# A change to a kernel

A Trainium2 kernel in Tile for eight cores. Each change is traced through the code before it is run; then its result is given, and at the end why.

## The inputs

From the reference program:

~~~python
D_MODEL = 1024
BATCH = 1
SEQ = 256
DEPTH = 2
N_HEADS = 16
HEAD_DIM = D_MODEL // N_HEADS
N_KV_GROUPS = 4
HEADS_PER_GROUP = N_HEADS // N_KV_GROUPS
N_BRANCH = 3
CMP_LEN = 32
CMP_STRIDE = 16
CMP_HIDDEN = 4 * HEAD_DIM
SLC_LEN = 64
SLC_TOP_N = 16
WINDOW = 512
Q_BLOCK = 64
D_FF = 2816
CONV_WIDTH = 3
RMS_EPS = 1e-6
NEG_INF = -1e30
FORCE_SCORE = 1e30
kernel_name = "yoco_shortconv_nsa_macaron_trunk"
_drawn_inputs = setup_float32
def setup_float32(seed: int = 0) -> dict:
    key = jax.random.key(0)
    ks = jax.random.split(key, 20)
    f32 = jnp.float32
    D = D_MODEL
    n_a = DEPTH // 2
    n_b = DEPTH - n_a
    kv_cols = N_BRANCH * 2 * N_KV_GROUPS * HEAD_DIM
    def dense(k, shape, fan_in):
        return jax.random.normal(k, shape, f32) * fan_in ** -0.5
    def small(k, shape, s):
        return jax.random.normal(k, shape, f32) * s
    return {
        "x": jax.random.normal(ks[0], (BATCH, SEQ, D), f32),
        "c": jax.random.normal(ks[1], (BATCH, D), f32),
        "ada_w": dense(ks[2], (DEPTH, D, 9 * D), D),
        "ada_b": small(ks[3], (DEPTH, 9 * D), 0.01),
        "norm_g": 1.0 + small(ks[4], (DEPTH, 3, 2, D), 0.05),
        "ffn_w_in": dense(ks[5], (DEPTH, 2, D, 2 * D_FF), D),
        "ffn_w_out": dense(ks[6], (DEPTH, 2, D_FF, D), D_FF),
        "a_w_in": dense(ks[7], (n_a, D, 3 * D), D),
        "a_conv": dense(ks[8], (n_a, CONV_WIDTH, D), CONV_WIDTH),
        "a_w_out": dense(ks[9], (n_a, D, D), D),
        "kv_norm_g": 1.0 + small(ks[10], (D,), 0.05),
        "kv_ada_w": dense(ks[11], (D, 2 * D), D),
        "kv_ada_b": small(ks[12], (2 * D,), 0.01),
        "kv_w": dense(ks[13], (D, kv_cols), D),
        "cmp_pos": small(ks[14], (2, CMP_LEN, HEAD_DIM), 0.1),
        "cmp_w1": dense(ks[15], (2, CMP_LEN * HEAD_DIM, CMP_HIDDEN), CMP_LEN * HEAD_DIM),
        "cmp_w2": dense(ks[16], (2, CMP_HIDDEN, HEAD_DIM), CMP_HIDDEN),
        "b_w_in": dense(ks[17], (n_b, D, N_HEADS * HEAD_DIM + N_BRANCH * N_HEADS), D),
        "b_w_out": dense(ks[18], (n_b, N_HEADS * HEAD_DIM, D), N_HEADS * HEAD_DIM),
    }
def setup_float32(seed=0):
    import zlib
    import numpy as np
    out = dict(_drawn_inputs(seed))
    spreads = {}
    factors = {'ada_b': 2.838, 'kv_norm_g': 3.079, 'kv_ada_b': 8.0, 'cmp_pos': 9.158}
    for name, (base, spread) in spreads.items():
        noise = np.random.default_rng([zlib.crc32(name.encode()), seed]).standard_normal(out[name].shape)
        drawn = base * np.exp(spread * noise) if base else spread * noise
        out[name] = jnp.asarray(drawn.astype(out[name].dtype))
    for name, factor in factors.items():
        out[name] = (out[name] * factor).astype(out[name].dtype)
    return out
def setup_inputs():
    return {k: jnp.asarray(v).astype(jnp.bfloat16) for k, v in setup_float32(0).items()}
~~~

## The kernel

This version passes the check below. Parts that the changes do not touch are left out, as marked.

~~~python
import math
import concourse.bass as bass
from concourse import mybir
BF = mybir.dt.bfloat16
F32 = mybir.dt.float32
ALU = mybir.AluOpType
ACT = mybir.ActivationFunctionType
AX = mybir.AxisListType
GROUPS = [list(range(8))]
W8 = ("core_a", "core_b", "hbm")
D = 1024
NEG = -1e30
# ... lines 13 to 24 left out
class K:
# ... lines 26 to 28 left out
        self.ins = {k: full(v) for k, v in ins.items()}
        self.out = full(outs[0])
    def t(self, shape, dt, name, pool=None):
        return (pool or self.cp).tile(shape, dt, name=name)
    def ps(self, tag, shape, dt=F32):
        return self.pp[tag].tile(shape, dt, name="ps_" + tag)
    def load(self, out, in_):
        return self.nc.sync.dma_start(out=out, in_=in_)
    def exchange(self, dst, src, pace=0, **pat):
        cc = self.cc
        sem = self.sems.pop(0)
        inc = cc.remote_dma_broadcast_einops(dst, src, remote_sem=sem, **pat)
        if pace and self.queue:
            self.pump(pace, self.nc.gpsimd.nop())
        cc.wait_inc(sem, inc, acquire=[dst])
    def buffers(self):
# ... lines 45 to 48 left out
        self.mkr = self.t([128, 8, 2], F32, "mk_rcv")
        self.cr = self.t([128, 8, 16], BF, "c_rcv")
        every = self.yr[0] + self.yr[1] + self.hr[0] + self.hr[1] + self.kr + list(self.mr.values()) + [self.mkr, self.cr]
        full = lambda v: v[tuple(slice(None) for _ in v.shape)]
        return [full(v) for v in every]
    def sigmoid(self, out, z, scale=1.0):
        nc = self.nc
        nc.vector.tensor_scalar_max(out, z, -40.0 / scale)
        nc.scalar.activation(out, out, ACT.Exp, scale=-scale)
        nc.scalar.activation(out, out, ACT.Ln, bias=1.0)
        return nc.scalar.activation(out, out, ACT.Exp, scale=-1.0)
    def rsqrt(self, y, ss):
        self.nc.scalar.activation(y, ss, ACT.Ln, scale=1.0 / D, bias=self.eps[:])
        self.nc.scalar.activation(y, y, ACT.Exp, scale=-0.5)
    def load_vecs(self):
        nc, ins = self.nc, self.ins
# ... lines 65 to 68 left out
        self.load(v1[0:8, :], rows(ins["c"], "b"))
        self.load(v1[8:104, :], ins["norm_g"].rearrange("l s j (c q) -> (l s j c) q", q=128))
        self.load(v2[0:72, :], rows(ins["ada_b"][0:1], "b"))
        self.v = (v1, v2, v3)
    def load_late_vecs(self):
        ins, v3 = self.ins, self.v[2]
        rows = lambda ap, n: ap.rearrange(n + " (c q) -> (" + n + " c) q", q=128)
        self.q(0.1, v3[0:72, :], rows(ins["ada_b"][1:2], "b"))
        self.q(0.1, v3[72:80, :], ins["kv_norm_g"].rearrange("(c q) -> c q", q=128))
        self.q(0.1, v3[80:96, :], ins["kv_ada_b"].rearrange("(c q) -> c q", q=128))
        self.q(0.1, v3[96:99, :], ins["a_conv"][0])
        self.q(0.1, v3[99:115, :], ins["cmp_pos"].rearrange("k (j l) d -> (k j) (l d)", l=2))
    def consts(self):
        nc = self.nc
        ident = self.t([128, 128], BF, "ident")
        nc.gpsimd.memset(ident[:], 0.0)
        nc.gpsimd.affine_select(out=ident[:], in_=ident[:], compare_op=ALU.not_equal, fill=1.0, base=0, pattern=[[-1, 128]], channel_multiplier=1)
        self.ident = ident
        self.eps = self.t([128, 1], F32, "eps")
        nc.vector.memset(self.eps[:], EPS)
        self.ones = self.t([128, 128], BF, "ones")
# ... lines 90 to 95 stand in the diff
        nc = self.nc
        mask = self.t([128, 128], BF, "mask")
        nc.gpsimd.memset(mask[:], 0.0)
        nc.gpsimd.affine_select(out=mask[:], in_=mask[:], compare_op=ALU.is_ge, fill=NEG, base=0, pattern=[[-1, 128]], channel_multiplier=1)
        self.mask = mask
        self.cmask = []
        for a in range(2):
            m = self.t([128, 16], BF, f"cmask{a}")
# ... lines 104 to 109 stand in the diff
        it = self.t([128, 544], F32, "iota")
        nc.gpsimd.iota(it[:, 0:256], pattern=[[1, 256]], base=0, channel_multiplier=0, allow_small_or_imprecise_dtypes=True)
# ... lines 112 to 117 stand in the diff
        nc.vector.tensor_copy(own[:], slope[:, bass.ds(self.pid_v * 2, 2)])
        hi = self.t([128, 2], BF, "slope_hi")
        nc.vector.tensor_copy(hi[:], own[:])
        lo = self.t([128, 2], BF, "slope_lo")
        nc.vector.tensor_tensor(lo[:], own[:], hi[:], ALU.subtract)
        self.qa, self.ka = [], []
        for j in range(2):
            q = self.t([128, 256], BF, f"qa{j}")
            k = self.t([128, 528], BF, f"ka{j}")
            nc.gpsimd.memset(q[:], 0.0)
            nc.gpsimd.memset(k[:], 0.0)
            r = 64 if j == 0 else 0
            for off, s in ((0, hi), (32, lo)):
                nc.vector.tensor_copy(q[r + off:r + off + 1, :], s[r + off:r + off + 1, j:j + 1].to_broadcast([1, 256]))
# ... lines 132 to 137 stand in the diff
        while self.queue and us > 0:
            t, out, in_ = self.queue.pop(0)
            i = self.load(out, in_)
            if after is not None:
                self.tc.add_manual_dep(i.ins, after.ins.name, mybir.DependencyInfo(mybir.DependencyClass.Sync, mybir.DependencyReason.DATA), reason="load pacing")
            us -= t
    def load_ada(self, layer, sub):
        w = self.ap_.tile([128, 8, 384], BF, name="ada_w")
        src = self.ins["ada_w"][layer].rearrange("(k p) f -> p k f", p=128)
        for k in range(0, 8, 4):
            self.q(1.2, w[:, k:k + 4], src[:, k:k + 4, bass.ds(self.pid_s * 384 + sub * 3072, 384)])
        self.ada_w[layer, sub] = w
    def load_ffn(self, layer, i):
        nc, ins = self.nc, self.ins
        w = self.t([128, 8, 2, 352], BF, f"win{layer}{i}")
        src = ins["ffn_w_in"][layer, i].rearrange("(k p) f -> p k f", p=128)
# ... lines 154 to 156 left out
        wo = self.t([128, 3, D], BF, f"wout{layer}{i}")
        self.q(0.8, wo[:, 0, :], ins["ffn_w_out"][layer, i, 0:128])
        self.q(0.8, wo[:, 1, :], ins["ffn_w_out"][layer, i, 128:256])
        self.q(0.7, wo[0:96, 2, :], ins["ffn_w_out"][layer, i, 256:352])
        return w, wo
    def load_conv(self):
        ins = self.ins
        w = self.t([128, 8, 3, 128], BF, "wconv")
        src = ins["a_w_in"][0].rearrange("(k p) f -> p k f", p=128)
# ... lines 166 to 168 left out
        wo = self.t([128, 1, D], BF, "wconvo")
        self.q(0.8, wo[:, 0, :], ins["a_w_out"][0])
        return w, wo
    def load_kv(self):
        ins = self.ins
        wa = self.t([128, 8, 256], BF, "kvada")
        for k in range(0, 8, 4):
            self.q(0.8, wa[:, k:k + 4], ins["kv_ada_w"].rearrange("(k p) f -> p k f", p=128)[:, k:k + 4])
        src = ins["kv_w"].rearrange("(k p) f -> p k f", p=128)
        g = (self.pid_s // 2) * 64
        wk = self.t([128, 8, 2, 64], BF, "wk")
        wv = self.t([128, 8, 2, 64], BF, "wv")
        wc = self.t([128, 8, 64], BF, "wc")
        self.kvq = []
        self.kvq.append((0.8, wc[:], src[:, :, bass.ds(g + (self.pid_s % 2) * 256, 64)]))
        for b in range(2):
            self.kvq.append((0.8, wk[:, :, b, :], src[:, :, bass.ds(g + (b + 1) * 512, 64)]))
            self.kvq.append((0.8, wv[:, :, b, :], src[:, :, bass.ds(g + (b + 1) * 512 + 256, 64)]))
        w1 = self.t([128, 16, 256], BF, "cmpw1")
        for j in range(0, 16, 4):
            self.kvq.append((0.8, w1[:, j:j + 4], ins["cmp_w1"][0].rearrange("(j p) h -> p j h", p=128)[:, j:j + 4]))
        w2 = self.t([128, 2, 64], BF, "cmpw2")
        self.kvq.append((0.2, w2[:], ins["cmp_w2"][0].rearrange("(j p) h -> p j h", p=128)))
        return wa, wk, wv, wc, w1, w2
    def load_nsa(self):
        ins = self.ins
        src = ins["b_w_in"][0].rearrange("(k p) f -> p k f", p=128)
# ... lines 196 to 200 left out
        wo = self.t([128, 1, D], BF, "wnsao")
        self.q(0.8, wo[:, 0, :], ins["b_w_out"][0])
        return wq, wga, wo
    def start_late(self):
        self.vt3 = self.vec(2, 115)
    def matvec(self, w, n):
        p = self.ps("sm", [128, n])
        for i in range(n):
# ... lines 209 to 278 stand in the diff
            for c in range(8):
                nc.tensor.transpose(p[:, c, :], xn[:, c * 128:(c + 1) * 128], self.ident[:])
            h = self.t([128, 8, 128], BF, f"xh{a}")
            nc.vector.tensor_copy(h[:, 0:4], p[:, 0:4])
            nc.scalar.copy(h[:, 4:8], p[:, 4:8])
            self.xh.append(h)
            yield
        p = self.ps("b2", [128, 8, 32], BF)
        for c in range(8):
            nc.tensor.transpose(p[:, c, :], self.xo[:, c * 128:(c + 1) * 128], self.ident[0:32, 0:32])
        self.x = []
        for a in range(2):
            x = self.xp[a].tile([128, 8, 16], F32, name=f"x{a}")
            nc.vector.tensor_copy(x[:], p[:, :, 16 * a:16 * a + 16])
            self.x.append(x)
    def start_h(self, a, A, B):
        nc = self.nc
        h = self.hp.tile([128, 8, 128], BF, name="h0")
        for c in (0, 2, 1, 4, 3, 6, 5, 7):
            if c % 2 and c < 7:
                nc.scalar.activation(h[:, c, :], self.xh[a][:, c, :], ACT.Identity, scale=A[:, c:c + 1], bias=B[:, c:c + 1])
            else:
                nc.vector.tensor_scalar(h[:, c, :], self.xh[a][:, c, :], A[:, c:c + 1], B[:, c:c + 1], ALU.mult, ALU.add)
        return lambda k: h[:, k, :]
# ... lines 303 to 335 stand in the diff
        nc = self.nc
        def mm(p, j):
            for k in range(8):
                nc.tensor.matmul(p, w[0][:, k, j, :], h(k), start=(k == 0), stop=(k == 7))
# ... lines 340 to 372 stand in the diff
        o = 128 * a
        if a == 0:
            self.vtok = self.t([128, 2, 2, 64], BF, "vtok")
            self.kvc = self.t([128, 256], BF, "kvc")
            self.wkd = self.t([128, 8, 2, 2, 64], BF, "wkd")
            self.wcd = self.t([128, 8, 2, 64], BF, "wcd")
# ... lines 379 to 385 stand in the diff
        for b in range(2):
            for k in range(8):
                nc.tensor.matmul(pk[:, b, :], self.wkd[:, k, b].rearrange("p j d -> p (j d)"), h(k), start=(k == 0), stop=(k == 7))
# ... lines 389 to 400 stand in the diff
        else:
            nc.vector.tensor_copy(self.kvc[64:128, 127:255], pc[64:128])
    def kv_cmp(self):
        nc = self.nc
        wa, wk, wv, wc, w1, w2 = self.w_kv
        pos = self.t([128, 16], BF, "posb")
        nc.vector.tensor_copy(pos[:], self.vt3[:, 99:115])
        pb = self.ps("sm", [128, 2])
        for m in range(2):
            for j in range(16):
                nc.tensor.matmul(pb[:, m:m + 1], w1[:, j, m * 128:(m + 1) * 128], pos[:, j:j + 1], start=(j == 0), stop=(j == 15))
        bias = self.t([128, 2], F32, "cmpb")
        nc.vector.tensor_copy(bias[:], pb[:])
        ph = self.ps("sm", [128, 2, 16])
# ... lines 415 to 419 left out
        for m in range(2):
            nc.vector.tensor_scalar_add(x[:, m, 0:15], ph[:, m, 0:15], bias[:, m:m + 1])
        x2 = self.t([128, 2, 16], F32, "cmp_x2")
        nc.vector.tensor_tensor(x2[:], x[:], x[:], ALU.mult)
        nc.vector.tensor_scalar(x2[:], x2[:], 0.044715, 1.0, ALU.mult, ALU.add)
        nc.vector.tensor_tensor(x2[:], x2[:], x[:], ALU.mult)
        s = self.t([128, 2, 16], F32, "cmp_s")
        self.sigmoid(s[:], x2[:], scale=2.0 * math.sqrt(2.0 / math.pi))
        hid = self.t([128, 2, 16], BF, "cmp_h")
        nc.vector.tensor_tensor(hid[:], s[:], x[:], ALU.mult)
# ... lines 430 to 432 left out
        po = self.ps("sm", [128, 16])
        for m in range(2):
            nc.tensor.matmul(po[:], w2d[:, m].rearrange("p j d -> p (j d)"), hid[:, m, :], start=(m == 0), stop=(m == 1))
# ... lines 436 to 443 stand in the diff
            s = slice(64 * j, 64 * j + 64)
            nc.vector.tensor_copy(self.ka[j][s, 512:528], two[s, 0, :])
        pv = self.ps("sm", [16, 64], BF)
        nc.tensor.transpose(pv[:], two[0:64, 1, :], self.ident[0:64, 0:64])
        self.vcmp = self.t([16, 64], BF, "vcmp")
        nc.vector.tensor_copy(self.vcmp[:], pv[:])
    def front_nsa(self, a, h, w, res):
        nc = self.nc
        wq, wga, wo = w
        o = 128 * a
        n = a + 1
        nk = 128 * n
# ... lines 456 to 525 stand in the diff
        def mm(f):
            y = self.ps(f"y{f}", [128, 512])
            for i in range(n):
                hh, kk = hid[i]
                nc.tensor.matmul(y[:], hh, wo[0:kk, i, f * 512:(f + 1) * 512], start=(i == 0), stop=(i == n - 1))
            return y
        y = mm(0)
        nc.vector.tensor_copy(snd[:, 0, 0:256], y[:, 0:256])
        nc.scalar.copy(snd[:, 0, 256:512], y[:, 256:512])
        y = mm(1)
        nc.vector.tensor_copy(snd[:, 1, 0:256], y[:, 0:256])
        nc.scalar.copy(snd[:, 1, 256:512], y[:, 256:512])
# ... lines 538 to 557 stand in the diff
    def residual(self, a, gate):
        nc = self.nc
        r = self.reduce(a)
        sq = self.wp.tile([128, 8, 16], BF, name="y_sq")
        nc.scalar.activation(sq[:], r[:], ACT.Square)
# ... lines 563 to 583 stand in the diff
            res.append(self.send_mod(self.kr[a], xk, stats, mkv[1], False))
    def next_h(self, a):
        self.hr[a].reverse()
        return self.hr[a][0]
    def send_mod(self, every, xa, stats, B, paced):
        nc = self.nc
        nc.vector.tensor_tensor(xa[:], xa[:], stats, ALU.mult)
        h = self.sp.tile([128, 8, 16], BF, name="h_snd")
        nc.vector.tensor_tensor(h[:], xa[:], self.colb(B), ALU.add)
        self.exchange(every[:].rearrange("p r c t -> p r (c t)"), h[:].rearrange("p c t -> p (c t)"), paced * self.budget, repeat="R p f -> S p R f")
        return lambda k: every[:, :, k, :]
    def finish(self, a):
        nc = self.nc
        xb = self.sp.tile([128, 8, 16], BF, name="h_snd")
# ... lines 598 to 603 stand in the diff
            nc.vector.tensor_copy(xr[:, c, :].rearrange("p (r t) -> p r t", r=8), every[:, :, c, :])
            nc.tensor.transpose(p[:, c, :], xr[:, c, :], self.ident[:])
        o = self.wp.tile([128, 8, 128], BF, name="x_out")
        nc.vector.tensor_copy(o[:, 0:4], p[:, 0:4])
        nc.scalar.copy(o[:, 4:8], p[:, 4:8])
        nc.sync.dma_start(out=self.out[0, a * 128:(a + 1) * 128, :], in_=o[:].rearrange("p c q -> p (c q)"))
    def front(self, i, a, h):
# ... lines 611 to 639 stand in the diff
        nc.scalar.preload_act_table_set("natural_log_exp_and_others")
        self.pid_s = nc.sync.partition_id()
# ... lines 642 to 648 stand in the diff
        w00 = self.load_ffn(0, 0)
        for _ in range(4):
# ... lines 651 to 657 left out
        self.w_kv = self.load_kv()
# ... lines 659 to 665 left out
        self.stages = [
# ... lines 667 to 670 left out
            (1, 1, self.front_nsa, wn),
# ... lines 672 to 721 stand in the diff
    with tc.tile_pool(name="cp", bufs=1) as cp, tc.tile_pool(name="ap", bufs=2) as ap_, tc.tile_pool(name="wp", bufs=2) as wp, \
            tc.tile_pool(name="sp", bufs=3) as sp, tc.tile_pool(name="hp", bufs=2) as hp, \
            tc.tile_pool(name="xp0", bufs=2) as xp0, tc.tile_pool(name="xp1", bufs=2) as xp1, \
            tc.tile_pool(name="ps_b", bufs=1, space=PS) as pb, tc.tile_pool(name="ps_s", bufs=2, space=PS) as psm:
        k.cp, k.ap_, k.wp, k.sp, k.hp, k.xp = cp, ap_, wp, sp, hp, (xp0, xp1)
        k.pp = {"b0": pb, "b1": pb, "b2": pb, "b3": pb, "y0": pb, "y1": pb, "sm": psm}
        k.run()
~~~

## The check

Each version is built for the chip and then run in the instruction-level simulator with its race detector on. The run must end, and the outputs must be finite and agree with the reference within bounds. A version can fail by a data race, a semaphore race, a deadlock, NaN or inf, wrong values, a read of memory that it has not written, or a refusal by the build. The simulator fills memory that was never written with NaN and refuses most reads of bytes that still belong to an earlier tile. Tile gives a tile its slot at its first write; tiles of one tag take their slots in the order in which the code first writes them, while other ready work may be reordered; a deadlock over slots is found when the kernel is built. The race detector takes semaphore waits and drains, with what follows from them, as order. Queue order serves between TensorE's matmuls and transposes, except in the row-tile case below; on another engine it does not order a compute instruction's write after an earlier compute instruction's read, whatever the distance. It also counts as data races, when nothing orders them, two engines on one PSUM bank and 32-partition quadrant, reads included; two matmuls from different row tiles of one tiling mode into one bank and quadrant; and two Pool instructions in which different Q7 cores both read or both write the same 16 partitions, the cores being counted from each operand's start partition. A wait on an engine's compute instruction covers its earlier compute instructions. Most reads of SBUF or PSUM bytes last written under another tensor's name are refused, padding included.

## Change 1, to the kernel above

~~~diff
--- before.py
+++ after.py
@@ -90,6 +90,8 @@
         nc.vector.memset(self.ones[:], 1.0)
         selr = self.t([128, 16], F32, "selr")
         nc.vector.reduce_sum(selr[:], ident[:].rearrange("p (r j) -> p j r", j=16), axis=AX.X)
+        self.identf = self.t([6, 6], F32, "identf")
+        nc.vector.tensor_copy(self.identf[:], ident[0:6, 0:6])
         self.sel = self.t([128, 16], BF, "sel")
         nc.vector.tensor_copy(self.sel[:], selr[:])
     def late_consts(self):
@@ -104,6 +106,7 @@
             nc.gpsimd.memset(m[:], 0.0)
             nc.gpsimd.affine_select(out=m[:], in_=m[:], compare_op=ALU.is_ge, fill=NEG, base=a * 128 - 31, pattern=[[-16, 16]], channel_multiplier=1)
             self.cmask.append(m)
+        yield
         self.valid = self.t([128, 1], F32, "valid")
         nc.gpsimd.memset(self.valid[:], 1.0)
         nc.gpsimd.affine_select(out=self.valid[:], in_=self.valid[:], compare_op=ALU.is_ge, fill=0.0, base=-31, pattern=[[0, 1]], channel_multiplier=1)
@@ -112,6 +115,7 @@
         nc.gpsimd.iota(it[:, 256:512], pattern=[[1, 256]], base=0, channel_multiplier=0, allow_small_or_imprecise_dtypes=True)
         nc.gpsimd.iota(it[:, 512:528], pattern=[[16, 16]], base=31, channel_multiplier=0, allow_small_or_imprecise_dtypes=True)
         nc.gpsimd.iota(it[:, 528:544], pattern=[[1, 16]], base=1, channel_multiplier=0, allow_small_or_imprecise_dtypes=True)
+        yield
         slope = self.t([128, 16], F32, "slope")
         nc.scalar.activation(slope[:], it[:, 528:544], ACT.Exp, scale=-0.5 * math.log(2.0))
         own = self.t([128, 2], F32, "slope_own")
@@ -132,6 +136,7 @@
                 nc.vector.tensor_copy(k[r + off:r + off + 1, :], it[r + off:r + off + 1, 0:528])
             self.qa.append(q)
             self.ka.append(k)
+            yield
     def q(self, us, out, in_):
         self.queue.append((us, out, in_))
     def pump(self, us, after=None):
@@ -209,70 +214,70 @@
             for k in range(8):
                 self.nc.tensor.matmul(p[:, i:i + 1], w[:, k, i * 128:(i + 1) * 128], self.sc[:, k:k + 1], start=(k == 0), stop=(k == 7))
         return p
-    def mods(self, layer, sub):
-        nc = self.nc
-        w = self.ada_w[layer, sub]
-        p = self.matvec(w, 3)
-        first = (layer, sub) == (0, 0)
+    def mods(self, layer, sub, pace=0):
+        nc = self.nc
+        V = nc.vector
+        kv = (layer, sub) == (1, 0)
+        p = self.matvec(self.ada_w[layer, sub], 3)
         mine = self.t([128, 3], F32, f"modm{layer}{sub}")
-        nc.vector.tensor_copy(mine[:], p[:])
+        V.tensor_copy(mine[:], p[:])
         every = self.mr[layer, sub]
-        self.exchange(every[:], mine[:], 7.0 if first else 0, repeat="R p f -> S p R f")
-        if first:
-            self.vt2 = self.vec(1, 72)
+        self.exchange(every[:], mine[:], 0 if kv else pace, repeat="R p f -> S p R f")
+        if kv:
+            p = self.matvec(self.w_kv[0], 2)
+            mine = self.t([128, 2], F32, "modmk")
+            V.tensor_copy(mine[:], p[:])
+            self.exchange(self.mkr[:], mine[:], pace, repeat="R p f -> S p R f")
+        yield
         m = self.t([128, 24], F32, f"mod{layer}{sub}")
         bias = (self.vt2 if layer == 0 else self.vt3)[:, sub * 24:sub * 24 + 24]
-        nc.vector.tensor_tensor(m[:], every[:].rearrange("p r f -> p (r f)"), bias, ALU.add)
+        V.tensor_tensor(m[:], every[:].rearrange("p r f -> p (r f)"), bias, ALU.add)
         gi = 8 + ((layer * 3 + sub) * 2) * 8
         A = self.t([128, 8], F32, f"modA{layer}{sub}")
-        nc.vector.scalar_tensor_tensor(A[:], m[:, 8:16], 1.0, self.vt1[:, gi:gi + 8], ALU.add, ALU.mult)
+        V.scalar_tensor_tensor(A[:], m[:, 8:16], 1.0, self.vt1[:, gi:gi + 8], ALU.add, ALU.mult)
         gt = self.t([128, 8], F32, f"modG{layer}{sub}")
-        nc.vector.scalar_tensor_tensor(gt[:], m[:, 16:24], 1.0 if sub == 1 else 0.5, self.vt1[:, gi + 8:gi + 16], ALU.mult, ALU.mult)
-        return A, m[:, 0:8], gt
-    def mods_kv(self):
-        nc = self.nc
-        p = self.matvec(self.w_kv[0], 2)
-        mine = self.t([128, 2], F32, "modmk")
-        nc.vector.tensor_copy(mine[:], p[:])
-        every = self.mkr
-        self.exchange(every[:], mine[:], repeat="R p f -> S p R f")
-        m = self.t([128, 16], F32, "modk")
-        nc.vector.tensor_tensor(m[:], every[:].rearrange("p r f -> p (r f)"), self.vt3[:, 80:96], ALU.add)
-        A = self.t([128, 8], F32, "modAk")
-        nc.vector.scalar_tensor_tensor(A[:], m[:, 8:16], 1.0, self.vt3[:, 72:80], ALU.add, ALU.mult)
-        return A, m[:, 0:8]
+        V.scalar_tensor_tensor(gt[:], m[:, 16:24], 1.0 if sub == 1 else 0.5, self.vt1[:, gi + 8:gi + 16], ALU.mult, ALU.mult)
+        self.M[layer, sub] = A, m[:, 0:8], gt
+        if kv:
+            m = self.t([128, 16], F32, "modk")
+            V.tensor_tensor(m[:], self.mkr[:].rearrange("p r f -> p (r f)"), self.vt3[:, 80:96], ALU.add)
+            A = self.t([128, 8], F32, "modAk")
+            V.scalar_tensor_tensor(A[:], m[:, 8:16], 1.0, self.vt3[:, 72:80], ALU.add, ALU.mult)
+            self.mkv = A, m[:, 0:8]
+        yield
     def vec(self, i, n):
         p = self.ps("sm", [128, 128], BF)
         self.nc.tensor.transpose(p[:, 0:n], self.v[i][0:n, :], self.ident[0:n, 0:n])
         o = self.t([128, 128], F32, f"vt{i + 1}")
         self.nc.vector.tensor_copy(o[:, 0:n], p[:, 0:n])
         return o
-    def start_vecs(self):
-        nc = self.nc
-        self.vt1 = self.vec(0, 104)
+    def start_c(self):
         s = self.t([128, 8], F32, "cs")
         self.sigmoid(s[:], self.vt1[:, 0:8])
         self.sc = self.t([128, 8], BF, "sc")
-        nc.vector.tensor_tensor(self.sc[:], s[:], self.vt1[:, 0:8], ALU.mult)
+        self.nc.vector.tensor_tensor(self.sc[:], s[:], self.vt1[:, 0:8], ALU.mult)
     def start_x(self):
         nc = self.nc
-        xf = self.t([128, 2, D], BF, "xf")
+        xf = [self.t([128, D], BF, f"xf{a}") for a in range(2)]
         xo = self.t([32, D], BF, "xo")
         pid = nc.scalar.partition_id()
         for a in range(2):
-            nc.scalar.dma_start(out=xf[:, a], in_=self.ins["x"][0, a * 128:a * 128 + 128])
+            nc.scalar.dma_start(out=xf[a][:], in_=self.ins["x"][0, a * 128:a * 128 + 128])
         for a in range(2):
             nc.scalar.dma_start(out=xo[16 * a:16 * a + 16, :], in_=self.ins["x"][0, bass.ds(pid * 16 + a * 128, 16), :])
         self.xf, self.xo = xf, xo
     def start_norm(self):
         nc = self.nc
         for a in range(2):
-            xa = self.xf[:, a, :]
+            xa = self.xf[a][:]
             sq = self.wp.tile([128, D], BF, name="x_fin")
             ss = self.t([128, 1], F32, f"x_ss{a}")
             nc.scalar.activation(sq[:], xa, ACT.Square, accum_out=ss[:])
             r = self.t([128, 1], F32, f"x_r{a}")
             self.rsqrt(r[:], ss[:])
+            if a == 0:
+                self.vt1 = self.vec(0, 104)
+                self.start_c()
             xn = self.wp.tile([128, D], BF, name="x_out")
             nc.vector.tensor_scalar_mul(xn[:], xa, r[:])
             p = self.ps(f"b{a}", [128, 8, 128], BF)
@@ -303,33 +308,61 @@
     def front_ffn(self, a, h, w, res):
         nc = self.nc
         win = w[0]
+        V, S = nc.vector, nc.scalar
         hid = self.wp.tile([128, 3, 128], BF, name="f_h")
-        gs = []
         size = (128, 128, 96)
+        e = [self.wp.tile([128, 128], F32, name=f"f_e{m}")[0:size[m]] for m in range(3)]
+        g = [None] * 3
         def mm(p, j, m):
             for k in range(8):
                 nc.tensor.matmul(p, win[:, k, j, m * 128:m * 128 + size[m]], h(k), start=(k == 0), stop=(k == 7))
+        def clamp(m):
+            g[m] = self.ps(f"b{m}", [128, 128])[0:size[m]]
+            mm(g[m], 0, m)
+            V.tensor_scalar_max(e[m], g[m], -40.0)
+        def exp(m):
+            S.activation(e[m], e[m], ACT.Exp, scale=-1.0)
+        def ln(m):
+            S.activation(e[m], e[m], ACT.Ln, bias=1.0)
+        def sig(m):
+            return S.activation(e[m], e[m], ACT.Exp, scale=-1.0)
         def gate(m):
-            q = size[m]
-            g = self.ps(f"b{m}", [128, 128])
-            mm(g[0:q], 0, m)
-            e = self.wp.tile([128, 128], F32, name=f"f_e{m}")
-            last = self.sigmoid(e[0:q], g[0:q])
-            nc.vector.tensor_tensor(e[0:q], e[0:q], g[0:q], ALU.mult)
-            gs.append(e)
-            return last
-        gate(0)
-        last = gate(1)
+            V.tensor_tensor(e[m], e[m], g[m], ALU.mult)
+        def up(m):
+            u = self.ps(("b3", "y1", "b0")[m], [128, 128])[0:size[m]]
+            mm(u, 1, m)
+            return u
+        def mul(m, u):
+            V.tensor_tensor(hid[0:size[m], m], e[m], u, ALU.mult)
+        clamp(0)
+        exp(0)
+        clamp(1)
+        yield
+        ln(0)
+        exp(1)
+        clamp(2)
+        last = sig(0)
         if w is self.stages[0][3]:
             self.pump(2.3, last)
         yield
+        ln(1)
+        gate(0)
+        u0 = up(0)
+        yield
+        sig(1)
+        u1 = up(1)
+        gate(1)
+        yield
+        exp(2)
+        mul(0, u0)
+        u2 = up(2)
+        yield
+        ln(2)
+        mul(1, u1)
+        yield
+        sig(2)
         gate(2)
-        yield
-        for m in range(3):
-            q = size[m]
-            u = self.ps(("b3", "y1", "b0")[m], [128, 128])
-            mm(u[0:q], 1, m)
-            nc.vector.tensor_tensor(hid[0:q, m], gs[m][0:q], u[0:q], ALU.mult)
+        mul(2, u2)
         yield
         res.extend([(hid[:, 0, :], 128), (hid[:, 1, :], 128), (hid[0:96, 2, :], 96)])
     def front_conv(self, a, h, w, res):
@@ -340,33 +373,30 @@
         if a == 0:
             self.cv = self.t([128, 258], F32, "conv_v")
             nc.vector.memset(self.cv[:, 0:2], 0.0)
+        V = nc.vector
         pc = self.ps("b0", [128, 128])
         mm(pc[:], 1)
         cs = self.wp.tile([128, 128], F32, name="c_s")
         nc.scalar.copy(cs[:], pc[:])
-        yield
         pu = self.ps("b1", [128, 128])
         mm(pu[:], 2)
         o = 128 * a
         v = self.cv
-        nc.vector.tensor_tensor(v[:, o + 2:o + 130], cs[:], pu[:], ALU.mult)
+        V.tensor_tensor(v[:, o + 2:o + 130], cs[:], pu[:], ALU.mult)
+        yield
+        pb = self.ps("b2", [128, 128])
+        mm(pb[:], 0)
         y = self.wp.tile([128, 128], F32, name="c_y")
         cw = self.vt3[:, 96:99]
-        nc.vector.tensor_scalar_mul(y[:], v[:, o:o + 128], cw[:, 0:1])
-        nc.vector.scalar_tensor_tensor(y[:], v[:, o + 1:o + 129], cw[:, 1:2], y[:], ALU.mult, ALU.add)
-        nc.vector.scalar_tensor_tensor(y[:], v[:, o + 2:o + 130], cw[:, 2:3], y[:], ALU.mult, ALU.add)
-        yield
-        pb = self.ps("b2", [128, 128])
-        mm(pb[:], 0)
+        V.tensor_scalar_mul(y[:], v[:, o:o + 128], cw[:, 0:1])
+        yield
+        V.scalar_tensor_tensor(y[:], v[:, o + 1:o + 129], cw[:, 1:2], y[:], ALU.mult, ALU.add)
+        yield
+        V.scalar_tensor_tensor(y[:], v[:, o + 2:o + 130], cw[:, 2:3], y[:], ALU.mult, ALU.add)
         b = self.wp.tile([128, 128], BF, name="c_b")
-        nc.vector.tensor_tensor(b[:], y[:], pb[:], ALU.mult)
+        V.tensor_tensor(b[:], y[:], pb[:], ALU.mult)
         yield
         res.append((b[:], 128))
-    def dense_h(self, h):
-        hc = self.wp.tile([128, 8, 128], BF, name="h_dense")
-        for k in range(8):
-            self.nc.vector.tensor_copy(hc[:, k, :].rearrange("p (r t) -> p r t", r=8), h(k))
-        return hc
     def kv_proj(self, a, h):
         nc = self.nc
         wa, wk, wv, wc, w1, w2 = self.w_kv
@@ -379,7 +409,6 @@
             for j in range(2):
                 nc.gpsimd.tensor_copy(self.wkd[:, :, :, j, :], wk[:])
                 nc.gpsimd.tensor_copy(self.wcd[:, :, j, :], wc[:])
-        hc = self.dense_h(h)
         pk = self.ps("b0", [128, 2, 128])
         pc = self.ps("b1", [128, 128])
         pv = self.ps("b2", [128, 128])
@@ -389,12 +418,16 @@
         for k in range(8):
             nc.tensor.matmul(pc[:], self.wcd[:, k].rearrange("p j d -> p (j d)"), h(k), start=(k == 0), stop=(k == 7))
         for k in range(8):
-            nc.tensor.matmul(pv[:], hc[:, k, :], wv[:, k].rearrange("p b d -> p (b d)"), start=(k == 0), stop=(k == 7))
+            nc.tensor.matmul(pv[:], wv[:, k].rearrange("p b d -> p (b d)"), h(k), start=(k == 0), stop=(k == 7))
         for j in range(2):
             s = slice(64 * j, 64 * j + 64)
             dst = self.ka[j][s, 0:512].rearrange("p (b t) -> p b t", b=2)[:, :, o:o + 128]
             nc.vector.tensor_copy(dst, pk[s])
-        nc.scalar.copy(self.vtok[:, a].rearrange("p b d -> p (b d)"), pv[:])
+        vT = self.wp.tile([128, 128], BF, name="v_T")
+        nc.scalar.copy(vT[:], pv[:])
+        pt = self.ps("b3", [128, 128], BF)
+        nc.tensor.transpose(pt[:], vT[:], self.ident[:])
+        nc.scalar.copy(self.vtok[:, a].rearrange("p b d -> p (b d)"), pt[:])
         nc.vector.tensor_copy(self.kvc[0:64, o:o + 128], pc[0:64])
         if a == 0:
             nc.vector.tensor_copy(self.kvc[64:128, 0:127], pc[64:128, 1:128])
@@ -436,8 +469,10 @@
         mine = self.t([128, 16], BF, "cmp_mine")
         nc.vector.memset(mine[:], 0.0)
         nc.vector.tensor_copy(mine[:, 0:15], po[:, 0:15])
+        self.exchange(self.cr[:], mine[:], repeat="R p f -> S p R f")
+    def cmp_out(self):
+        nc = self.nc
         every = self.cr
-        self.exchange(every[:], mine[:], repeat="R p f -> S p R f")
         two = self.t([128, 2, 16], BF, "cmp_two")
         nc.vector.tensor_copy(two[:], every[:, bass.ds((self.pid_v // 2) * 2, 2), :])
         for j in range(2):
@@ -456,70 +491,74 @@
         if a == 0:
             self.wg = self.t([128, 8, 3, 2], BF, "wg")
             nc.vector.tensor_copy(self.wg[:], wga[:].rearrange("p k (b i) -> p k b i", b=3)[:, :, :, bass.ds(self.pid_v * 2, 2)])
-        pq = self.ps("sm", [128, 128])
+        V, S = nc.vector, nc.scalar
+        pq = self.ps("b2", [128, 128])
         for k in range(8):
             nc.tensor.matmul(pq[:], wq[:, k, :], h(k), start=(k == 0), stop=(k == 7))
         for j in range(2):
             s = slice(64 * j, 64 * j + 64)
-            nc.vector.tensor_scalar_mul(self.qa[j][s, o:o + 128], pq[s, :], 0.125)
-        hc = self.dense_h(h)
-        pg = self.ps("sm", [128, 6])
+            V.tensor_scalar_mul(self.qa[j][s, o:o + 128], pq[s, :], 0.125)
+        pg = self.ps("b3", [6, 128])
         for k in range(8):
-            nc.tensor.matmul(pg[:], hc[:, k, :], self.wg[:, k].rearrange("p b j -> p (b j)"), start=(k == 0), stop=(k == 7))
-        sg = self.wp.tile([128, 6], F32, name="n_sg")
-        self.sigmoid(sg[:], pg[:])
+            nc.tensor.matmul(pg[:], self.wg[:, k].rearrange("p b j -> p (b j)"), h(k), start=(k == 0), stop=(k == 7))
+        sgT = self.wp.tile([6, 128], F32, name="n_sg")
+        self.sigmoid(sgT[:], pg[:])
         yield
         nm = self.wp.tile([128, 3, 2], F32, name="n_m")
         sm = self.wp.tile([128, 3, 2], F32, name="n_s")
         p = self.wp.tile([128, 2, 528], BF, name="n_p")
-        pc = self.ps("sm", [128, 2, 16])
-        for j in range(2):
-            nc.tensor.matmul(pc[:, j, :], self.qa[j][:, o:o + 128], self.ka[j][:, 512:528], start=True, stop=False)
-            nc.tensor.matmul(pc[:, j, :], self.ident[:], self.cmask[a][:], start=False, stop=True)
-        nc.vector.reduce_max(nm[:, 0, :], pc[:], axis=AX.X, negate=True)
         for j in range(2):
             sc = self.ps(f"b{j}", [128, 2, 256])
             for b in range(2):
                 nc.tensor.matmul(sc[:, b, 0:nk], self.qa[j][:, o:o + 128], self.ka[j][:, 256 * b:256 * b + nk], start=True, stop=False)
                 nc.tensor.matmul(sc[:, b, o:o + 128], self.ident[:], self.mask[:], start=False, stop=True)
-            nc.vector.reduce_max(nm[:, 1:3, j], sc[:, :, 0:nk], axis=AX.X, negate=True)
+            V.reduce_max(nm[:, 1:3, j], sc[:, :, 0:nk], axis=AX.X, negate=True)
             for b in range(2):
-                nc.scalar.activation(p[:, j, 256 * b:256 * b + nk], sc[:, b, 0:nk], ACT.Exp, bias=nm[:, 1 + b, j:j + 1], accum_out=sm[:, 1 + b, j:j + 1])
-            nc.scalar.activation(p[:, j, 512:528], pc[:, j, :], ACT.Exp, bias=nm[:, 0, j:j + 1], accum_out=sm[:, 0, j:j + 1])
+                S.activation(p[:, j, 256 * b:256 * b + nk], sc[:, b, 0:nk], ACT.Exp, bias=nm[:, 1 + b, j:j + 1], accum_out=sm[:, 1 + b, j:j + 1])
+            yield
+        if a == 0:
+            self.cmp_out()
+        pc = self.ps("b3", [128, 2, 16])
+        for j in range(2):
+            nc.tensor.matmul(pc[:, j, :], self.qa[j][:, o:o + 128], self.ka[j][:, 512:528], start=True, stop=False)
+            nc.tensor.matmul(pc[:, j, :], self.ident[:], self.cmask[a][:], start=False, stop=True)
+        V.reduce_max(nm[:, 0, :], pc[:], axis=AX.X, negate=True)
+        for j in range(2):
+            S.activation(p[:, j, 512:528], pc[:, j, :], ACT.Exp, bias=nm[:, 0, j:j + 1], accum_out=sm[:, 0, j:j + 1])
+        sg = self.ps("b2", [128, 6])
+        nc.tensor.transpose(sg[:], sgT[:], self.identf[:])
         wt = self.wp.tile([128, 3, 2], F32, name="n_w")
-        nc.vector.tensor_scalar_max(sm[:], sm[:], 1e-30)
-        nc.vector.reciprocal(sm[:], sm[:])
-        nc.vector.tensor_tensor(wt[:].rearrange("p b j -> p (b j)"), sm[:].rearrange("p b j -> p (b j)"), sg[:], ALU.mult)
+        V.tensor_scalar_max(sm[:], sm[:], 1e-30)
+        V.reciprocal(sm[:], sm[:])
+        V.tensor_tensor(wt[:].rearrange("p b j -> p (b j)"), sm[:].rearrange("p b j -> p (b j)"), sg[:], ALU.mult)
         if a == 0:
-            nc.vector.tensor_scalar_mul(wt[:, 0, :], wt[:, 0, :], self.valid[:])
-        yield
-        po = self.ps("sm", [128, 128])
-        for j in range(2):
-            pt = self.ps(f"b{2 + j}", [128, 4, 128], BF)
-            ptc = self.ps("sm", [16, 128], BF)
+            V.tensor_scalar_mul(wt[:, 0, :], wt[:, 0, :], self.valid[:])
+        yield
+        po = self.ps("y1", [128, 128])
+        pT = [self.wp.tile([128, 5, 128], BF, name="n_pT") for j in range(2)]
+        for j in range(2):
+            pt = self.ps(f"b{2 + j}", [128, 5, 128], BF)
             for b in range(2):
-                nc.vector.tensor_scalar_mul(p[:, j, 256 * b:256 * b + nk], p[:, j, 256 * b:256 * b + nk], wt[:, 1 + b, j:j + 1])
+                V.tensor_scalar_mul(p[:, j, 256 * b:256 * b + nk], p[:, j, 256 * b:256 * b + nk], wt[:, 1 + b, j:j + 1])
+            V.tensor_scalar_mul(p[:, j, 512:528], p[:, j, 512:528], wt[:, 0, j:j + 1])
+            for b in range(2):
                 for i in range(n):
                     nc.tensor.transpose(pt[:, b * n + i, :], p[:, j, 256 * b + 128 * i:256 * b + 128 * i + 128], self.ident[:])
-            nc.vector.tensor_scalar_mul(p[:, j, 512:528], p[:, j, 512:528], wt[:, 0, j:j + 1])
-            nc.tensor.transpose(ptc[:], p[:, j, 512:528], self.ident[:])
-            pT = self.wp.tile([128, 5, 128], BF, name="n_pT")
-            if j == 0:
-                nc.vector.tensor_copy(pT[:, 0:2 * n], pt[:, 0:2 * n])
-            else:
-                nc.scalar.copy(pT[:, 0:2 * n], pt[:, 0:2 * n])
-            nc.vector.tensor_copy(pT[0:16, 4], ptc[:])
+            nc.tensor.transpose(pt[0:16, 4, :], p[:, j, 512:528], self.ident[:])
+            S.copy(pT[j][:, 0:2 * n], pt[:, 0:2 * n])
+            S.copy(pT[j][0:16, 4], pt[0:16, 4])
+            yield
+        for j in range(2):
             s = slice(64 * j, 64 * j + 64)
             for b in range(2):
                 for i in range(n):
-                    nc.tensor.matmul(po[s, :], self.vtok[:, i, b, :], pT[:, b * n + i, :], start=(b == 0 and i == 0), stop=False)
-            nc.tensor.matmul(po[s, :], self.vcmp[:], pT[0:16, 4, :], start=False, stop=True)
-            if j == 0:
-                yield
+                    nc.tensor.matmul(po[s, :], self.vtok[:, i, b, :], pT[j][:, b * n + i, :], start=(b == 0 and i == 0), stop=False)
+            nc.tensor.matmul(po[s, :], self.vcmp[:], pT[j][0:16, 4, :], start=False, stop=True)
         oT = self.wp.tile([128, 128], BF, name="n_oT")
-        nc.vector.tensor_copy(oT[:], po[:])
+        V.tensor_copy(oT[:], po[:])
+        yield
         res.append((oT[:], 128))
-    def send_y(self, a, hid, wo):
+    def send_y(self, a, hid, wo, pace):
         nc = self.nc
         snd = self.sp.tile([128, 2, 512], BF, name="y_snd")
         n = len(hid)
@@ -538,20 +577,23 @@
         yield
         rcv = self.yr[a][0]
         self.yr[a].reverse()
-        self.exchange(rcv[:], snd[:].rearrange("p a b -> p (a b)"), self.budget, rearrange="R (S t) f -> S (R t) f")
+        self.exchange(rcv[:], snd[:].rearrange("p a b -> p (a b)"), pace, rearrange="R (S t) f -> S (R t) f")
         self.rcv[a] = rcv
     def reduce(self, a):
         r = self.ps("sm", [128, 8, 16])
         for c in range(8):
             self.nc.tensor.matmul(r[:, c, :], self.rcv[a][:, c * 128:(c + 1) * 128], self.sel[:], start=True, stop=True)
         return r
-    def rstd(self, sq):
-        nc = self.nc
+    def sumsq(self, sq):
         ss = self.ps("sm", [128, 16])
         for c in range(8):
-            nc.tensor.matmul(ss[:], self.ones[:], sq[:, c, :], start=(c == 0), stop=(c == 7))
+            self.nc.tensor.matmul(ss[:], self.ones[:], sq[:, c, :], start=(c == 0), stop=(c == 7))
         r = self.wp.tile([128, 16], F32, name="r_r")
-        self.rsqrt(r[:], ss[:])
+        return ss, r
+    def rln(self, ss, r):
+        self.nc.scalar.activation(r[:], ss[:], ACT.Ln, scale=1.0 / D, bias=self.eps[:])
+    def rexp(self, r):
+        self.nc.scalar.activation(r[:], r[:], ACT.Exp, scale=-0.5)
         return r[:].unsqueeze(1).to_broadcast([128, 8, 16])
     def colb(self, v):
         return v.unsqueeze(2).to_broadcast([128, 8, 16])
@@ -563,21 +605,30 @@
         yg = self.wp.tile([128, 8, 16], F32, name="y_g")
         nc.vector.tensor_tensor(yg[:], r[:], self.colb(gate[:]), ALU.mult)
         yield
-        rb = self.rstd(sq)
-        nc.vector.tensor_tensor(yg[:], yg[:], rb, ALU.mult)
+        ss, r = self.sumsq(sq)
+        self.rln(ss, r)
+        yield
+        nc.vector.tensor_tensor(yg[:], yg[:], self.rexp(r), ALU.mult)
+        yield
         x = self.xp[a].tile([128, 8, 16], F32, name=f"x{a}")
         nc.vector.tensor_tensor(x[:], yg[:], self.x[a][:], ALU.add)
         self.x[a] = x
-    def send_h(self, a, mods, mkv, res):
-        nc = self.nc
+        yield
+    def send_h(self, a, nxt, res):
+        nc = self.nc
+        mods = self.M[nxt]
+        mkv = self.mkv if nxt == (1, 0) else None
         x = self.x[a]
         sq = self.wp.tile([128, 8, 16], BF, name="h_sq")
         nc.scalar.activation(sq[:], x[:], ACT.Square)
         xa = self.wp.tile([128, 8, 16], F32, name="h_xa")
         nc.vector.tensor_tensor(xa[:], x[:], self.colb(mods[0][:]), ALU.mult)
         yield
-        stats = self.rstd(sq)
-        res.append(self.send_mod(self.next_h(a), xa, stats, mods[1], True))
+        ss, r = self.sumsq(sq)
+        yield
+        self.rln(ss, r)
+        stats = self.rexp(r)
+        res.append(self.send_mod(self.next_h(a), xa, stats, mods[1], False))
         if mkv:
             xk = self.wp.tile([128, 8, 16], F32, name="h_xk")
             nc.vector.tensor_tensor(xk[:], x[:], self.colb(mkv[0][:]), ALU.mult)
@@ -598,6 +649,7 @@
         nc.vector.tensor_copy(xb[:], self.x[a][:])
         every = self.next_h(a)
         self.exchange(every[:].rearrange("p r c t -> p r (c t)"), xb[:].rearrange("p c t -> p (c t)"), repeat="R p f -> S p R f")
+        yield
         xr = self.wp.tile([128, 8, 128], BF, name="x_fin")
         p = self.ps(f"b{a}", [128, 8, 128], BF)
         for c in range(8):
@@ -611,29 +663,24 @@
         l, s, kind, w = self.stages[i]
         hid = []
         yield from kind(a, h, w, hid)
-        yield from self.send_y(a, hid, w[-1])
+        yield from self.send_y(a, hid, w[-1], self.budget if a == 1 or i + 1 == len(self.stages) else 0)
     def chain(self, i, a, res):
         l, s = self.stages[i][:2]
         nxt = self.stages[i + 1][:2] if i + 1 < len(self.stages) else None
         yield from self.residual(a, self.M[l, s][2])
         if nxt:
-            yield from self.send_h(a, self.M[nxt], self.mkv if nxt == (1, 0) else None, res)
+            yield from self.send_h(a, nxt, res)
         else:
-            self.finish(a)
+            yield from self.finish(a)
     def spin(self, n):
         p = self.ps("y0", [128, 512])
         for i in range(n):
             self.nc.tensor.matmul(p[:].rearrange("p (a b) -> p a b", a=4), self.ones[:], self.ident[:].unsqueeze(1).to_broadcast([128, 4, 128]), start=True, stop=True)
-    def weave(self, pattern, *gens):
-        def step(i):
-            if i:
-                with self.tc.high_priority(40):
-                    return next(gens[i], self)
-            return next(gens[i], self)
+    def weave(self, pattern, **gens):
         for c in pattern:
-            step(int(c))
-        for i in range(len(gens)):
-            while step(i) is not self:
+            next(gens[c], None)
+        for g in gens.values():
+            for _ in g:
                 pass
     def run(self):
         nc, tc = self.nc, self.tc
@@ -642,7 +689,7 @@
         self.pid_v = nc.vector.partition_id()
         self.queue, self.ada_w, self.rcv, self.M = [], {}, [None, None], {}
         self.mkv = None
-        self.budget = 2.3
+        self.budget = 4.4
         self.load_vecs()
         self.start_x()
         self.load_ada(0, 0)
@@ -672,50 +719,60 @@
             (1, 2, self.front_ffn, w11),
         ]
         E = mybir.EngineType
-        with tc.manual_schedule(engines={E.PE, E.Pool, E.SP}):
+        with tc.manual_schedule(engines={E.PE, E.Pool, E.SP, E.DVE, E.Activation}):
             shared = self.buffers()
             with tc.collective(replica_groups=GROUPS, shared_outs=shared, sems=34) as cc:
                 self.cc, self.sems = cc, list(cc.sems)
                 self.main()
     def main(self):
         self.xh = []
-        self.start_vecs()
         norm = self.start_norm()
         next(norm)
-        self.M[0, 0] = self.mods(0, 0)
+        mod = self.mods(0, 0, 7.0)
+        next(mod)
         for _ in norm:
             pass
-        self.spin(8)
-        h = [self.start_h(a, self.M[0, 0][0], self.M[0, 0][1]) for a in range(2)]
-        self.late_consts()
+        self.vt2 = self.vec(1, 72)
+        for _ in mod:
+            pass
+        self.spin(4)
+        A, B, _ = self.M[0, 0]
+        h = [self.start_h(a, A, B) for a in range(2)]
         hkv = [None, None]
         n = len(self.stages)
-        PAT = "01010100"
-        prev = None
+        late = self.late_consts()
+        next(late)
+        done = iter(())
+        prev, mod = None, done
         for i in range(n):
             for a in range(2):
                 res = []
+                if i == 3 and a == 0:
+                    self.weave("", L=late)
                 f = self.front(i, a, h[a])
-                if prev:
-                    self.weave(PAT, f, self.chain(*prev, res))
-                    if res:
-                        h[prev[1]] = res[0]
-                        if len(res) > 1:
-                            hkv[prev[1]] = res[1]
-                else:
-                    self.weave("", f)
+                pat = "FCFCFCFCMFCLFCFCF"
+                if i == 1:
+                    pat = "FCFCFCFCFMLCCC"
+                if (i, a) == (n - 1, 1):
+                    pat = "FCFCFCFCFCFFFF"
+                c = self.chain(*prev, res) if prev else done
+                self.weave(pat, F=f, C=c, M=mod, L=late if i in (1, 2) else done)
+                if res:
+                    h[prev[1]] = res[0]
+                    if len(res) > 1:
+                        hkv[prev[1]] = res[1]
+                if (i, a) == (0, 0):
                     self.start_late()
-                prev = (i, a)
+                prev, mod = (i, a), done
                 if a == 0 and i + 1 < n:
-                    nxt = self.stages[i + 1][:2]
-                    self.M[nxt] = self.mods(*nxt)
-                    if nxt == (1, 0):
-                        self.mkv = self.mods_kv()
+                    mod = self.mods(*self.stages[i + 1][:2], self.budget)
+                    next(mod)
+                self.spin(2)
                 if i == 3:
                     self.kv_proj(a, hkv[a])
                     if a == 1:
                         self.kv_cmp()
-        self.weave("", iter(()), self.chain(*prev, []))
+        self.weave("", C=self.chain(*prev, []))
 def kernel(tc, ins, outs):
     k = K(tc, ins, outs)
     PS = bass.MemoryType.PSUM
~~~

### Trace

1. Hunks in order.
- `consts`: new `identf` [6,6] F32, copied from `ident[0:6, 0:6]`.
- `late_consts`: becomes a generator with five yields.
- `mods`: becomes a generator that absorbs `mods_kv`; it sets `self.M` and `self.mkv`. It uses `sm`, `mr`, `mkr`.
- `start_vecs` becomes `start_c`, with `vt1` made inside `start_norm`; `xf` is split in two tiles.
- `front_ffn`: reordered over b0, b1, b2, b3, y1, b0.
- `front_conv`: yields moved; b0, b1, b2.
- `kv_proj`: `dense_h` goes; V is formed transposed in b2, copied to `v_T`, transposed into b3.
- `kv_cmp` split: `cmp_out` runs later.
- `front_nsa`: `sm` tiles move to b2, b3, y1; gates are formed as [6,128].
- `send_y`, `rstd`, `residual`, `send_h`, `finish`: paces and yields.
- `weave`, `run`, `main`: keyed generators, budget 4.4, DVE and Activation under manual order.

2. `identf`: does a writer precede its read? `nc.vector.tensor_copy(self.identf[:], ident[0:6, 0:6])` writes all 36 values from a filled identity. The reader is `nc.tensor.transpose(sg[:], sgT[:], self.identf[:])`: K = 6, input [6,128], output [128,6], all F32. The Trainium skill gives a transpose as `in.T @ identity`, output in PSUM in the input dtype. Shapes and dtypes agree.

3. Gates. `pg` is [6,128]: stationary `self.wg[:, k]` flattened gives six contiguous columns (3x2), moving `h(k)` is [128,8,16], 128 columns. Row b*2+j becomes column b*2+j of `sg`, matching `sm` viewed as `p (b j)`. Values are right. `sg` is the only PSUM input of the multiply that makes `wt`.

4. V path. Old: tokens on output partitions, needing a dense stationary. New: `pv` rows are (b d), columns tokens. `vT` is BF, `pt` is BF [128,128], and the transpose gives token rows and (b d) columns, which is what `vtok[:, a]` holds. Stationary `wv[:, k]` is 128 contiguous elements; the strided `h(k)` is only a moving operand, as in the `pk` matmuls. This closes.

5. With DVE and Activation in written order, can a PSUM tag with one slot be wanted before its earlier tile's last reader is written? FFN: g0=b0, g1=b1, g2=b2, u0=b3, u1=y1, u2=b0.
- b0: `gate(0)`, last reader of g0, is in step 3; `up(2)` is in step 5.
- y1: `mul(1, u1)` is in step 6; `send_y` writes y1 in step 8.
- b1 and b2: read in `gate(1)` and `gate(2)`, before the next front.
- Readers in e: clamp, exp, ln, exp, gate for each m come in that order; `ln(1)` follows `exp(1)`, `sig(2)` follows `ln(2)`.
No cycle.

6. NSA tags. `pq` in b2 is read by the two `qa` copies; `sg` takes b2 next and is read into `wt` in the same step; `pt` for j=0 takes b2 after that. `pg` in b3 is read by the clamp, then `pc` takes b3 and both exps read it, then `pt` for j=1. `sc` in b0/b1 is consumed in its own step. `po` in y1 is copied to `oT` before `send_y` reuses y1. Two `n_pT` tiles meet two slots; both are read by the closing loop before the next front's writes. Conv holds `pb` in b2 across three yields, and C, M and L never use b2.

7. Does `pT` read unwritten bytes? For a=0, n=1: slots 0 and 1 written, `pt[:, 0:2]` copied, matmuls use b*1+0 = 0, 1. For a=1, n=2: slots 0 to 3. Slot 4 uses only rows 0:16, written and copied. `pt` is 5*128*2 = 1280 bytes, inside one 2048-byte bank. Both evacuations are on ScalarE, so no two readers share the bank.

8. `sm` has two slots. `send_h` now holds `ss` over a yield: `ss, r = self.sumsq(sq)`, `yield`, `self.rln(ss, r)`. What else can use `sm` between? Only the F step's `cmp_out` `pv`, one tile, read at once; the other slot serves. The matvecs run at `next(mod)`, outside a weave. No deadlock.

9. `finish` uses b0 while front (5,1) uses b0. Pattern `FCFCFCFCFCFFFF`: C1 to C4 are `residual`, C5 is `finish` up to its new yield. The transposes come in the drain, and `weave` drains F before C. So b0 is taken after u2 is read.

10. Is `self.M[nxt]` set before `send_h`? In `FCFCFCFCMFCLFCFCF` four Cs run first: square/`yg`, sumsq, multiply, x. M follows, and only the fifth C evaluates `mods = self.M[nxt]`. In `FCFCFCFCFMLCCC` M also follows four Cs. For (i+1,0), M was set in (i,1). `mkv` is set in the same M step, during (2,1), ahead of chain (2,0). At start, `vt1` and `sc` are made before the first yield of `norm`, so `next(mod)` finds them; `vt2` is made before `mod` resumes.

11. `late_consts`: the first `next(late)` makes masks. Weave (1,0) passes `L=late` and drains it, so `qa`/`ka` exist before `kv_proj` at stage 3. `cmp_out` runs at stage 4, a=0, after the `cr` exchange and before `pc` reads `ka[..., 512:528]`; `vcmp` is read later still. The key split is sound.

12. Semaphores: mods 6, kv 1, cmp 1, `send_y` 12, `send_h` 10, `kr` 2, finish 2, total 34, equal to `sems=34`. Every core writes the same order. Reusing `yr` or `hr` two stages on still needs a peer to have received this core's later send, which depends on its reads.

13. Loads. A load still queued when its tile is read would be a read of unwritten bytes. Nominal pumps before `mods(0,1)`: 7.0+2.3 = 9.3 now, 11.6 before. Before front (1,0): 9.3+4.4+2.3+4.4 = 20.4. Before `mods(1,0)`: 29.2 against about 32.3. Before `kv_proj(0)`: about 38. Rough needs, with the first FFN taken as loaded early, are 2.9 for the first mark, about 21 for `mods(1,0)`, and about 32 for `kv_proj(0)`. The queue order is in left-out lines, so this cannot be closed exactly; the printed sums leave slack.

14. Pump dependency: `last = sig(0)` returns an Activation instruction, and the loads wait on it. That instruction depends only on g0 and earlier loads, so SP cannot wait in a circle. Space: `v_T` adds 512 bytes per partition, while `h_dense` frees 4096.

15. Weighing: no fault follows from the printed lines. The riskiest new accesses are the reuse of b2 and b3 in `front_nsa`, closed by `V.tensor_tensor(wt[:]...` reading `sg` before `pt` is written, and the shifted load pacing, open only through unseen queue order. The forecast is that the version passes, with an early-read failure as the main residual risk.

Verdict before the run: it passes the check (chance of passing: 83 in 100).

### Result

The version passed the check.

## Why change 1 passed

A near version deadlocked:

~~~text
concourse.bass_interp.DeadlockException: Deadlock detected!
Tile ps_b0_2440 (needed by I-2442, InstMatmult from kernel.py::656) is waiting for a slot of tag 'ps_b0' (without tag= or offset=, a tile's tag is its name) of pool 'ps_b' (bufs=1); all of that tag's slots are held by ps_b0_2426.
If the tiles on a line above must be live at the same time, raise bufs= for their tag or give some of them another tag.
Core 0, ins I-2444, InstMatmult from kernel.py::656 deadlocked waiting for instruction I-2442, InstMatmult from kernel.py::656 to start in instruction I-2444
[cut]
~~~

From that version to this one:

~~~diff
--- before.py
+++ after.py
@@ -650,4 +650,5 @@
         every = self.next_h(a)
         self.exchange(every[:].rearrange("p r c t -> p r (c t)"), xb[:].rearrange("p c t -> p (c t)"), repeat="R p f -> S p R f")
+        yield
         xr = self.wp.tile([128, 8, 128], BF, name="x_fin")
         p = self.ps(f"b{a}", [128, 8, 128], BF)
@@ -671,5 +672,5 @@
             yield from self.send_h(a, nxt, res)
         else:
-            self.finish(a)
+            yield from self.finish(a)
     def spin(self, n):
         p = self.ps("y0", [128, 512])
@@ -753,4 +754,6 @@
                 if i == 1:
                     pat = "FCFCFCFCFMLCCC"
+                if (i, a) == (n - 1, 1):
+                    pat = "FCFCFCFCFCFFFF"
                 c = self.chain(*prev, res) if prev else done
                 self.weave(pat, F=f, C=c, M=mod, L=late if i in (1, 2) else done)
~~~

In weave (5,1) the chain of (5,0) ends in `finish(0)`, which takes one-slot tag `b0` through `p = self.ps(f"b{a}", ...)`. The front takes it in F5 (`u2 = up(2)`) and last reads it in F7 (`mul(2, u2)`).

Without the new yield and pattern, `FCFCFCFCMFCLFCFCF` runs all of `finish` at C5, between F5 and F6. DVE, now in `manual_schedule`, must then issue `nc.vector.tensor_copy(o[:, 0:4], p[:, 0:4])` before `mul(2, u2)`. The copy needs the transposes, the transposes need the slot, and the slot needs the multiply.

The message shows ps_b0_2440 waiting for a slot held by ps_b0_2426, at the `InstMatmult` on kernel.py::656, which is the transpose in `finish`. Tiles of one tag are first written in code order, and no `b0` tile comes between `u2` and `p` of `finish`, so ps_b0_2426 is `u2`.

The passing version stops C5 at the new `yield` and gives the weave `FCFCFCFCFCFFFF`. With the yield alone, the old pattern would put C6 before F7 (not run). The drain takes F before C.

The kernel before the change ran `finish` at its C2, before its last `u` took `b0`, and DVE was not in the manual set.

The deciding rule, from the message and the stated slot rules: a one-slot tag frees only after the holder's last access (here its last reader), which must not come behind the waiter, by data or in a fixed order.

On a chip. No chip run of this version is shown, and a pass in the simulator leaves that open.

The trace in hindsight. The forecast was right. Step 9 decided it: finish's transposes come after `u2` is read. Step 15 nevertheless named `front_nsa` as the riskiest place.

Step 6, "across three yields", is false: `pb` is taken after the first yield and read after two more. Step 8's "Only the F step's cmp_out" is false: `cmp_out` is F4, and `ss` is held from C6 to C7. Step 14's "depends only on g0 and earlier loads" is false: in the manual Activation order `sig(0)` follows `exp(1)`, which needs g1. Step 1's "five yields" is false: `late_consts` has three `yield` statements, and they run four times. Step 10's "ahead of chain (2,0)" is false as written: M comes after that chain's first four steps, ahead of its `send_h`.

The sums 9.3, 20.4, 29.2 and 34 recount correctly. "About 38" leaves out the 4.4 that `mods(1,1)` pumps at its `next(mod)` before `kv_proj(0)`; the nominal sum is 42.4, which only adds slack. Step 13 rested on left-out queue lines and an estimate of needs; the pass settles its early-read doubt.

To carry over. When an engine is moved under manual order and generators are interleaved, list for each one-slot PSUM tag the step that takes it and the step that last reads it, and check that no other generator takes the tag between them.
